# A change to a kernel

A Trainium2 kernel in raw Bass. Each change is traced through the code before it is run; then its result is given, and at the end why.

## The inputs

From the reference program:

~~~python
D_MODEL = 1024
BATCH = 1
SEQ = 256
DEPTH = 2
CHUNK = 64
Q_BLOCK = 128
N_MEM = 256
H_A = 4
DQK_A = 64
DV_A = 2 * DQK_A
H_B = 4
DH_B = 64
LEFT_CHUNKS = 8
REL_MAX = 128
H_C = 4
DH_C = 64
H_IDX = 8
D_IDX = 64
TOPK_MAX = 256
D_MIX = H_A * DV_A + H_B * DH_B + H_C * DH_C
SPLITS = (H_A * 2 * DQK_A, H_A * 2 * DQK_A, H_A * DV_A,
          H_B * DH_B, H_B * DH_B, H_B * DH_B,
          H_C * DH_C, H_C * DH_C, H_C * DH_C,
          H_IDX * D_IDX, D_IDX, H_IDX)
N_IN = sum(SPLITS)
H_X = 4
DH_X = D_MODEL // H_X
D_FF = 2816
N_EXPERTS = 8
TOP_K = 2
D_FF_E = 3584
ALPHA = (2.0 * DEPTH) ** 0.25
BETA = (8.0 * DEPTH) ** -0.25
LN_EPS = 1e-5
RMS_EPS = 1e-6
NEG_INF = -1e30
kernel_name = "hybrid_chunk_causal_diff_band_dsa_moe_encoder"
_drawn_inputs = setup_inputs
def setup_inputs(seed: int = 0) -> dict:
    key = jax.random.key(seed)
    ks = jax.random.split(key, 27)
    def nrm(k, shape, scale):
        return jax.random.normal(k, shape, jnp.float32) * scale
    n_dense = (DEPTH + 1) // 2
    n_moe = DEPTH // 2
    return {
        'x': nrm(ks[0], (BATCH, SEQ, D_MODEL), 1.0),
        'mem': nrm(ks[1], (BATCH, N_MEM, D_MODEL), 1.0),
        'w_in': nrm(ks[2], (DEPTH, D_MODEL, N_IN), D_MODEL ** -0.5),
        'lam_q1': nrm(ks[3], (DEPTH, DQK_A), 0.1),
        'lam_k1': nrm(ks[4], (DEPTH, DQK_A), 0.1),
        'lam_q2': nrm(ks[5], (DEPTH, DQK_A), 0.1),
        'lam_k2': nrm(ks[6], (DEPTH, DQK_A), 0.1),
        'diff_norm_g': 1.0 + nrm(ks[7], (DEPTH, DV_A), 0.02),
        'rel_bias': nrm(ks[8], (DEPTH, H_B, 2 * REL_MAX + 1), 0.1),
        'w_out': nrm(ks[9], (DEPTH, D_MIX, D_MODEL), D_MIX ** -0.5 * BETA),
        'ln1_g': 1.0 + nrm(ks[10], (DEPTH, D_MODEL), 0.02),
        'ln1_b': nrm(ks[11], (DEPTH, D_MODEL), 0.02),
        'xattn_wq': nrm(ks[12], (DEPTH, D_MODEL, D_MODEL), D_MODEL ** -0.5),
        'xattn_wk': nrm(ks[13], (DEPTH, D_MODEL, D_MODEL), D_MODEL ** -0.5),
        'xattn_wv': nrm(ks[14], (DEPTH, D_MODEL, D_MODEL), D_MODEL ** -0.5),
        'xattn_wo': nrm(ks[15], (DEPTH, D_MODEL, D_MODEL), D_MODEL ** -0.5 * BETA),
        'ln2_g': 1.0 + nrm(ks[16], (DEPTH, D_MODEL), 0.02),
        'ln2_b': nrm(ks[17], (DEPTH, D_MODEL), 0.02),
        'ffn_w1': nrm(ks[18], (n_dense, D_MODEL, D_FF), D_MODEL ** -0.5),
        'ffn_w3': nrm(ks[19], (n_dense, D_MODEL, D_FF), D_MODEL ** -0.5),
        'ffn_w2': nrm(ks[20], (n_dense, D_FF, D_MODEL), D_FF ** -0.5 * BETA),
        'moe_router': nrm(ks[21], (n_moe, D_MODEL, N_EXPERTS), D_MODEL ** -0.5),
        'moe_w1': nrm(ks[22], (n_moe, N_EXPERTS, D_MODEL, D_FF_E), D_MODEL ** -0.5),
        'moe_w3': nrm(ks[23], (n_moe, N_EXPERTS, D_MODEL, D_FF_E), D_MODEL ** -0.5),
        'moe_w2': nrm(ks[24], (n_moe, N_EXPERTS, D_FF_E, D_MODEL), D_FF_E ** -0.5 * BETA),
        'ln3_g': 1.0 + nrm(ks[25], (DEPTH, D_MODEL), 0.02),
        'ln3_b': nrm(ks[26], (DEPTH, D_MODEL), 0.02),
    }
def setup_inputs(seed=0):
    import zlib
    import numpy as np
    out = dict(_drawn_inputs(seed))
    spreads = {}
    factors = {'diff_norm_g': 5.533, 'rel_bias': 7.602}
    for name, (base, spread) in spreads.items():
        noise = np.random.default_rng([zlib.crc32(name.encode()), seed]).standard_normal(out[name].shape)
        drawn = base * np.exp(spread * noise) if base else spread * noise
        out[name] = __import__('jax').numpy.asarray(drawn.astype(out[name].dtype))
    for name, factor in factors.items():
        out[name] = (out[name] * factor).astype(out[name].dtype)
    return out
~~~

## The kernel

This version passes the check below. Parts that the changes do not touch are left out, as marked.

~~~python
import math
from contextlib import ExitStack
import numpy as np
import concourse.bass as bass
from concourse import mybir
P = 128
F32 = mybir.dt.float32
F32R = mybir.dt.float32r
BF16 = mybir.dt.bfloat16
I32 = mybir.dt.int32
ALU = mybir.AluOpType
ACT = mybir.ActivationFunctionType
# ... lines 13 to 28 left out
    def __init__(self, sem, per_layer, step=1):
        self.sem, self.per_layer, self.step = sem, per_layer, step
# ... lines 31 to 36 left out
        self.eng, self.sem, self.n = eng, sem, 0
# ... lines 38 to 110 left out
at = PLAN.index(("tile", "KX3", "a"))
PLANS[0] = [x for x in PLANS[0][:at] + PLANS[0][at + 1:at + 5] + PLANS[0][at:at + 1] + PLANS[0][at + 5:]]
INNER = [("ahead", "KX2", "a")]
STEPS_DONE = [(x, layer) for plan, layer in ((PLANS[0], 0), (INNER, 0), (PLANS[1], 1)) for x in plan]
TILES = [(x[1], layer + (x[0] == "ahead")) for x, layer in STEPS_DONE if x[0] in ("tile", "ahead", "sums")]
TILE_NO = {tile: i for i, tile in enumerate(TILES)}
FOUR = {"OA0": 4, "OA1": 5, "TC1": 4, "YA1": 4, "TX2": 4, "HX2": 4, "HT2": 4, "HF2": 4,
        "TC2": 5, "YB1": 5, "TX3": 5, "HX3": 5, "HT3": 5, "HF3": 5}
BANK = {}
for tile in TILES:
    if tile in (("HT2", 0), ("HT3", 0)):
        BANK[tile] = 5 if tile[0] == "HT2" else 0
    elif tile[0] in FOUR and tile not in (("HF2", 1), ("HF3", 1)):
        BANK[tile] = FOUR[tile[0]]
    else:
        BANK[tile] = 6 + sum(b >= 6 for b in BANK.values()) % 2
EARLIER = {tile: [t for t in TILES[:i] if BANK[t] == BANK[tile]][-1:] for i, tile in enumerate(TILES)}
LAST = {x[1]: "v" if x[2] == "s" else x[2] for x in PLAN + PLANS[1] if x[0] == "tile"}
TAKEN_NO = {tile: sum(LAST[t[0]] == LAST[tile[0]] for t in TILES[:i + 1]) for i, tile in enumerate(TILES)}
# ... lines 130 to 136 left out
SLOTS = 3
def through(group):
    return GROUPS.index("C0" if group == "B0" else group) + 1
def hybrid_encoder(nc, x, mem, w_in, lam_q1, lam_k1, lam_q2, lam_k2, diff_norm_g, rel_bias, w_out,
                   ln1_g, ln1_b, xattn_wq, xattn_wk, xattn_wv, xattn_wo, ln2_g, ln2_b,
                   ffn_w1, ffn_w3, ffn_w2, moe_router, moe_w1, moe_w3, moe_w2, ln3_g, ln3_b, out):
    _, SEQ, D = x.shape
    N_MEM = mem.shape[1]
    DEPTH = w_in.shape[0]
    N_IN = w_in.shape[2]
    D_FF = ffn_w1.shape[2]
    N_EXPERTS, D_FF_E = moe_w1.shape[1], moe_w1.shape[3]
    KT = D // P
    TB = SEQ // P
    ALPHA = (2.0 * DEPTH) ** 0.25
    assert (SEQ, N_MEM, D, TB, KT, DEPTH) == (256, 256, 1024, 2, 8, 2)
# ... lines 153 to 170 left out
    PAIRS = D_FF // (2 * P)
    assert PAIRS % 2 == 1 and PAIRS * 2 * P == D_FF
    FFN = len(PIECES[0])
    INSIDE = FFN + 3 * PAIRS - 1
    FFN_LAST = INSIDE + len(PIECES[1])
    BEGINS = [0, INSIDE, FFN_LAST + 1]
    PIECE_NO = {piece: begin + i for begin, part in zip(BEGINS, PIECES) for i, piece in enumerate(part)}
# ... lines 178 to 180 left out
    REFILL = {(ends(name, layer) if (name, layer) != ("KX2", 1) else name, layer): g
              for (name, layer), g in PIECE_NO.items()}
    ALL = BEGINS[2] + len(PIECES[2])
    EXTRA = (2 * SEQ - 1) // (P + 1)
    assert EXTRA == 3 and TB == 2
    with ExitStack() as ctx:
        def sb(name, shape, dt=F32):
            return ctx.enter_context(nc.sbuf_tensor(name, shape, dt))
        def sem(name):
            return ctx.enter_context(nc.semaphore(name))
        PS = ctx.enter_context(nc.psum_tensor("PS", [P, 8, 512], F32))
        floats = {}
        arena_at = 0
        for name, n in (("RAW", SLOTS * PIECE), ("SPH", SLOTS * PIECE), ("SPL", SLOTS * PIECE),
                        ("QK", M_ALL * SEQ), ("VN", TB * D), ("KX", KT * N_MEM), ("VX", TB * D),
                        ("XTH", KT * SEQ), ("XTL", KT * SEQ), ("YMH", KT * N_MEM), ("YML", KT * N_MEM),
                        ("E", 3072), ("PT", 3072), ("H", TB * D),
# ... lines 198 to 203 left out
        def over(name, shape, dt=F32, region=None, at=0):
            return nc.alloc_sbuf_tensor_at(name, shape, dt, offset=arena_base + 4 * (floats[region or name] + at))
        RAW = over("RAW", [P, SLOTS * PIECE])
        SPH = over("SPH", [P, SLOTS * PIECE], F32R)
        SPL = over("SPL", [P, SLOTS * PIECE], F32R)
        QK = over("QK", [P, M_ALL, SEQ])
        H = over("H", [P, TB, D])
        N = sb("N", [P, TB, D])
        VN = over("VN", [P, TB, D])
        KX = over("KX", [P, KT, N_MEM])
        VX = over("VX", [P, TB, D])
        XTH = over("XTH", [P, KT, SEQ], F32R)
        XTL = over("XTL", [P, KT, SEQ], F32R)
        YMH = over("YMH", [P, KT, N_MEM], F32R)
        YML = over("YML", [P, KT, N_MEM], F32R)
        E = over("E", [P, 3072])
        PT = over("PT", [P, 3072])
        WI = sb("WI", [P, TB, H_IDX])
        GB = sb("GB", [P, 2, D])
        gb_at = nc.sbuf_base - 4 * 2 * D
        HK = over("HK", [P, 2, H_B, P])
# ... lines 225 to 248 left out
        wi_turned = PT[:, 0:SEQ]
# ... lines 250 to 257 left out
        EV = {
            "A0": E[:, 0:1024].rearrange("p (h k) -> p h k", k=P),
            "A1": E[:, 1024:3072].rearrange("p (h k) -> p h k", k=2 * P),
            "B0": E[:, 0:512].rearrange("p (h k) -> p h k", k=P),
            "C0": E[:, 512:1024].rearrange("p (h k) -> p h k", k=P),
            "B1": E[:, 1024:2048].rearrange("p (h k) -> p h k", k=2 * P),
            "C1": E[:, 2048:3072].rearrange("p (h k) -> p h k", k=2 * P),
            "X0": E[:, 0:1024].rearrange("p (h k) -> p h k", k=2 * P),
            "X1": E[:, 1024:2048].rearrange("p (h k) -> p h k", k=2 * P),
        }
        DOT = {1: E[:, 1024:3072].rearrange("p (h k) -> p h k", k=2 * P),
               0: E[:, 0:1024].rearrange("p (h k) -> p h k", k=P)}
# ... lines 270 to 293 left out
        def tile_bank(name, layer):
            return PS[:, BANK[name, layer], :]
# ... lines 296 to 304 left out
        S3H = {"a": SPH[:, second_free], "b": over("S3bh", [P, PIECE], F32R, "E")[:]}
        S3L = {"a": SPL[:, second_free], "b": over("S3bl", [P, PIECE], F32R, "PT", 1024)[:]}
        S2H = {"a": over("S2ah", [P, PIECE], F32R, "H")[:], "b": over("S2bh", [P, PIECE], F32R, "E", PIECE)[:]}
# ... lines 308 to 311 left out
        XGH = over("XGH", [P, KT, PAIR * P], F32R, "XTH")
        XGL = over("XGL", [P, KT, PAIR * P], F32R, "XTL")
# ... lines 314 to 317 left out
        LASTH, LASTL = [over(f"LAST{x}", [P, FE], F32R, f"XT{x}")[:] for x in "HL"]
        small_at = turned_at + 2 * FE
        small = over("small", [P, 2 * FE], F32, "RAW", small_at)
        SIL, HID = small[:, 0:FE], small[:, FE:2 * FE]
        ONES = over("ONES", [P, TB, PAIR * P], F32, "RAW", PIECE)
        ONET = over("ONET", [P, PAIR, TB, P], F32R, "RAW", small_at + 2 * FE)
        YH = over("YH", [P, HALF], F32R, "RAW", small_at + 2 * FE + PAIR * TB * P)[:]
        YL = over("YL", [P, HALF], F32R, "RAW", small_at + 2 * FE + PAIR * TB * P + HALF)[:]
# ... lines 326 to 331 stand in the diff
        iota_s = sb("iota_s", [P, 2 * P])
        before = sb("before", [P, P])
        ones = sb("ones", [P, P])
        router = sb("router", [P, KT, N_EXPERTS])
        logit = over("logit", [P, TB, 16], F32, "RAW", tables_at)
        best = over("best", [P, TB, 8], F32, "RAW", tables_at + 32)
# ... lines 338 to 401 left out
        rows_done = Signal(sem("rows_done"), 2)
        acc_ready = Signal(sem("acc_ready"), 16)
        sum_done = Signal(sem("sum_done"), 12)
        var_ready = Signal(sem("var_ready"), 8)
        rstd_ready = Signal(sem("rstd_ready"), 8)
        norm_done = Signal(sem("norm_done"), 6)
# ... lines 408 to 413 stand in the diff
        ffn_lo = sem("ffn_lo")
        ffn_down = sem("ffn_down")
        ffn_first_rows = sem("ffn_first_rows")
        def by_place(name):
            return {c: sem(f"{name}_{c}") for c in "ab"}
        loaded1, loaded3, loaded2 = by_place("loaded1"), by_place("loaded3"), by_place("loaded2")
# ... lines 420 to 474 left out
        def used(eng, g):
# ... lines 476 to 482 left out
            p, part = (g - FFN + 1) // 3, (g - FFN + 1) % 3
            if g == FFN_LAST:
                eng.wait_ge(ffn_down, PAIRS)
            elif g == FFN:
                eng.wait_ge(ffn_g, 1)
            elif g == FFN + 1:
                eng.wait_ge(ffn_u, 1)
            elif part == 0:
                eng.wait_ge(ffn_g, p + 1)
            elif part == 1:
                eng.wait_ge(ffn_down, p)
            else:
                eng.wait_ge(ffn_u, p + 1)
# ... lines 496 to 509 left out
        def _(sp):
            for b in range(TB):
                sp.dma_start(N[:, b, :], x[0, b * P:(b + 1) * P, :]).then_inc(s_x, 16)
            def small_rows():
                for b in range(TB):
                    sp.dma_start(E[:, b * D:(b + 1) * D], mem[0, b * P:(b + 1) * P, :]).then_inc(s_mem, 16)
                sp.wait_ge(rows_blank, 1)
                for i, (gg, bb) in enumerate([(ln3_g, ln3_b), (ln1_g, ln1_b), (ln2_g, ln2_b)]):
                    r = i * 2 * KT
                    first, layers = (KT, 1) if i == 0 else (0, DEPTH)
                    for rows, src in ((rows_g, gg), (rows_b, bb)):
                        sp.dma_start(rows[r + first:r + 2 * KT, :],
# ... lines 522 to 525 left out
            def layer_pieces(part):
# ... lines 527 to 530 left out
                for name, layer in PIECES[part]:
# ... lines 532 to 691 left out
        def _(pe):
            mm = pe.matmul
            def turn(dst, src, n=P):
                return pe.transpose(dst, src, iden[0:n, 0:n])
            def mm3(dst, wh, wl, xh, xl, start, stop):
                mm(dst, wh, xh, start=start, stop=False)
                mm(dst, wh, xl, start=False, stop=False)
                return mm(dst, wl, xh, start=False, stop=stop)
# ... lines 700 to 723 left out
            def taken(name, layer):
                who = LAST[name]
                pe.wait_ge(tile_taken[who], TAKEN_NO[name, layer])
# ... lines 727 to 750 left out
            def fold():
                pe.wait_ge(fold_ready, 1)
                mm(PS[:, 5, 64:64 + 2 * N_EXPERTS], ones[:], folds[:], start=True, stop=True).then_inc(fold_made, 1)
# ... lines 754 to 767 left out
            def project_small(g, layer):
                bank = begin("KI", layer)
                WH, WL = [w[:, 0:KT * P].rearrange("p (t n) -> p t n", t=KT) for w in parts(g)]
# ... lines 771 to 782 left out
            def project_turned(name, g, XH, XL, layer):
                bank = begin(name, layer)
                WH, WL = [by_tiles(w) for w in parts(g)]
# ... lines 786 to 794 left out
            def rows_product(dsts, g, XH, XL):
                WH, WL = [by_tiles(w) for w in parts(g)]
# ... lines 797 to 806 left out
            def accumulate(name, layer):
# ... lines 808 to 810 left out
                WH, WL = [by_half(w) for w in parts(PIECE_NO[name, layer])]
                first = j % 2 * (KT // 2)
# ... lines 813 to 902 left out
            def scores_x(b, layer):
                if b == 0:
                    taken(ends("KX3", layer), layer)
                group_free(f"X{b}", layer)
                for h in range(H_X):
                    if b == 0:
                        taken(f"QX{h}", layer)
                    for c in range(2):
                        last = mm(score(f"X{b}", h), QK[:, 2 * h + c, b * P:(b + 1) * P], KX[:, 2 * h + c, :],
# ... lines 912 to 926 left out
            def values_a(b, layer):
# ... lines 928 to 931 left out
                for name in ["VA0", "VA1"] + halves:
                    taken(name, layer)
                for h in range(H_A):
                    for k, part in enumerate(halves):
                        last = mm(bank[:, h * P:(h + 1) * P], PTV[part][:, h, :], VN[:, k, h * P:(h + 1) * P],
                                  start=(k == 0), stop=(k == len(halves) - 1))
                ready(last)
            def values_bc(b, layer):
                bank = begin(f"OBC{b}", layer)
                for name in ["VC"] + (["TB0", "TC0"] if b == 0 else ["TB1", "TB2", "TC1", "TC2"]):
                    taken(name, layer)
                for g, off in (("B", 512), ("C", 768)):
                    halves = [f"T{g}0"] if b == 0 else [f"T{g}1", f"T{g}2"]
                    for h in range(4):
                        c = off - 512 + h * 64
                        for k, part in enumerate(halves):
                            last = mm(bank[:, c:c + 64], PTV[part][:, h, :],
# ... lines 949 to 951 left out
            def values_x(h, layer):
                if h == 0:
                    for name in ("TX2", "TX3", "VX2", "VX3"):
                        taken(name, layer)
                bank = begin(f"OX{h}", layer)
                for c in range(2):
                    for k in range(2):
                        last = mm(bank[:, c * SEQ:(c + 1) * SEQ], VX[:, k, (2 * h + c) * P:(2 * h + c + 1) * P],
# ... lines 960 to 968 left out
            def tile(name, layer):
# ... lines 970 to 982 left out
                elif kind in ("QI", "QA", "KA", "QB", "KB", "QC", "KC", "QX"):
                    project_turned(name, g, XTH, XTL, layer)
                elif kind == "VX":
                    project_rows(name, g, YMH, YML, layer)
                elif kind[0] == "V":
                    project_rows(name, g, XTH, XTL, layer)
# ... lines 989 to 1001 left out
            def body(layer):
                pe.wait_ge(ffn_hidden, layer * PAIRS)
# ... lines 1004 to 1020 left out
            def feed_forward():
                FIRST_FFN = FFN
                def up(slot, split, bank, signal, first=False):
                    pe.wait_ge(lo_done, split)
                    r = slice(slot * PIECE, (slot + 1) * PIECE)
                    WH, WL = by_tiles(SPH[:, r]), by_tiles(SPL[:, r])
                    for m in range(2):
                        c = slice(m * P, (m + 1) * P)
# ... lines 1029 to 1036 stand in the diff
                    pe.wait_ge(ffn_lo, made_)
                    r = slice(slot * PIECE, (slot + 1) * PIECE)
                    WH, WL = by_rows(SPH[:, r]), by_rows(SPL[:, r])
                    for b in range(TB):
                        for f in range(2):
                            for half in range(2):
                                c = slice(half * HALF, (half + 1) * HALF)
                                q = slice(b * P, (b + 1) * P)
                                last = mm3(PS[:, 2 * half + b, :], FHH[:, f, q], FHL[:, f, q], WH[:, f, c],
                                           WL[:, f, c], first and f == 0, final and f == 1)
                        if final and b == 0:
# ... lines 1048 to 1067 stand in the diff
            def mixture():
                pe.wait_ge(chosen_done, 1)
                mm(PS[:, 5, 0:8], before[:], chosen[:, 0, :], start=True, stop=True)
                mm(PS[:, 5, 8:16], before[:], chosen[:, 1, :], start=True, stop=False)
                mm(PS[:, 5, 8:16], ones[:], chosen[:, 0, :], start=False, stop=True).then_inc(rank_ready, 1)
                mm(PS[:, 1, 0:8], ones[:], chosen[:, 0, :], start=True, stop=False)
                mm(PS[:, 1, 0:8], ones[:], chosen[:, 1, :], start=False, stop=True).then_inc(count_ready, 1)
                pe.wait_ge(rank_done, 1)
                pe.wait_ge(rows_hi, TB)
                def gather(m, part, k, width=PAIR * P):
                    rows = HRH if part == 0 else HRL
                    if part == 0:
                        pe.wait_ge(one_done, m + 1)
                        after(pe, silu_done, k)
                    for q, bank in enumerate(GATHER_BANKS):
                        if part == 1:
                            pe.wait_ge(gather_hi, m * 4 + (q + 1))
                        for t in range(2):
                            c = slice((2 * q + t) * P, (2 * q + t + 1) * P)
                            for b in range(TB):
                                last = mm(PS[:, bank, t * 2 * P:t * 2 * P + width], rows[:, b, c], ONE[:, b, 0:width],
                                          start=(b == 0), stop=(b == 1))
                        last.then_inc(gather_ready, 1)
                def up(c, which, k, x, fresh_lo=None):
                    after(pe, (lo1 if which == 0 else lo3)[c], k + 1)
                    if c == "a":
                        after(pe, silu_done if which == 0 else hidden_done, k)
                    WH, WL = (S1H, S1L) if which == 0 else (S3H, S3L)
                    WH, WL = [w[c].rearrange("p (t n) -> p t n", t=KT // 2) for w in (WH, WL)]
                    dst = PS[:, 2 + 2 * which, :]
                    ts = range(KT // 2) if c == "a" else range(KT // 2, KT)
                    s = slice(x * P, (x + 1) * P)
                    for i, t in enumerate(ts):
                        mm(dst, XGH[:, t, s], WH[:, i, :], start=(t == 0), stop=False)
                        mm(dst, XGH[:, t, s], WL[:, i, :], start=False, stop=False)
                    if fresh_lo is not None:
                        pe.wait_ge(gather_lo, fresh_lo)
                    for i, t in enumerate(ts):
                        last = mm(dst, XGL[:, t, s], WH[:, i, :], start=False, stop=(t == KT - 1))
                    last.then_inc((g_ready if which == 0 else u_ready)[c], 1)
# ... lines 1108 to 1113 left out
                def last_down(k, n):
                    after(pe, turned_done, k + 1)
                    for half in range(2):
                        q = slice(half * HALF, (half + 1) * HALF)
                        for c in "ab":
                            if half == 0:
                                after(pe, lo2[c], k + 1)
                            WH, WL = by_rows(S1H[c]), by_rows(S1L[c])
                            for f in range(2):
                                r = slice((f if c == "a" else 2 + f) * P, (f + 1 if c == "a" else 3 + f) * P)
                                last = mm3(PS[:, half, :], LASTH[:, r], LASTL[:, r], WH[:, f, q], WL[:, f, q],
                                           False, c == "b" and f == 1)
                        last.then_inc(w2_used["ab"[half]], 1)
                def down(c, k, n, first, final, earlier=True):
                    after(pe, lo2[c], k + 1)
                    if c == "a":
                        after(pe, turned_done, k + 1)
                        if first and earlier:
                            pe.wait_ge(y_lo, n * 2)
                    WH, WL = by_rows(S2H[c]), by_rows(S2L[c])
                    for f in range(2):
                        block = f if c == "a" else 2 + f
                        r = slice(block * P, (block + 1) * P)
                        for half in range(2):
                            q = slice(half * HALF, (half + 1) * HALF)
                            last = mm3(PS[:, half, :], HTH[:, r], HTL[:, r], WH[:, f, q], WL[:, f, q],
                                       first and block == 0, final and block == 3)
                    last.then_inc(w2_used[c], 1)
                def scatter(n, m, x, i, last_step=False):
# ... lines 1143 to 1149 left out
                    for k, part in enumerate(y_parts(half, last_step)):
                        last = mm(scatter_bank(i, last_step), ONET[:, x, b, :], part, start=(k == 0), stop=(k == 1))
# ... lines 1152 to 1160 left out
                def expert(n, m, x, earlier, next_gather=None, besides=None, final=False):
# ... lines 1162 to 1166 left out
                    up("a", 0, k0, x, m * 4 + 4 if x == 0 else None)
                    if earlier:
                        turn_hidden(k0 - 1)
                    up("b", 0, k0, x)
                    up("a", 1, k0, x)
                    up("b", 1, k0, x)
# ... lines 1173 to 1176 left out
                    up("a", 0, k, x)
                    turn_hidden(k - 1)
                    up("b", 0, k, x)
# ... lines 1180 to 1182 left out
                    up("a", 1, k, x)
                    up("b", 1, k, x)
# ... lines 1185 to 1288 left out
        def _(act):
            a = nc.scalar
            act.sem_inc(silu_done, 1)
            def high(dst, src):
                return a.activation(dst, src, ACT.Copy)
            def split(g):
                act.wait_ge(raw_loaded[g % SLOTS], 16 * (g // SLOTS + 1))
                if g >= SLOTS:
                    used(act, g - SLOTS)
                if is_small(g):
                    for dst, src in zip(small_places(SPH, g), small_raw(g)):
                        last = high(dst, src)
                else:
                    last = high(cut(SPH, g), cut(RAW, g))
                last.then_inc(hi_done, 1)
            split(0)
# ... lines 1305 to 1318 left out
            def turned(kind, layer):
                def affine(k):
                    name = f"{kind}{k}"
                    act.wait_ge(tile_ready, TILE_NO[name, layer] + 1)
                    for t in range(2):
                        last = a.activation(TURN[k][:, t * SEQ:(t + 1) * SEQ],
                                            tile_bank(name, layer)[:, t * SEQ:(t + 1) * SEQ],
# ... lines 1326 to 1339 left out
            def take(name, layer):
# ... lines 1341 to 1346 left out
                a.activation(dst, src, ACT.Copy).then_inc(tile_taken["a"], 1)
            def take_high(name, layer):
                act.wait_ge(tile_ready, TILE_NO[name, layer] + 1)
                dst, _, src = split_places(name, layer)
                if name[:2] == "YA":
                    last = a.activation(dst, src, ACT.Copy, scale=gain[:, bass.ds(layer, 1)])
                else:
                    last = a.activation(dst, src, ACT.Copy)
                last.then_inc(part_hi.sem, 1)
            def exps(group, layer):
                i = GROUPS.index(group)
# ... lines 1358 to 1371 left out
            def body(layer):
                for step in PLANS[layer]:
                    kind, name = step[0], step[1]
                    piece = (f"{name}{step[2]}", layer) if kind == "acc" else (name, layer + (kind == "ahead"))
                    if piece in PIECE_NO:
                        g = PIECE_NO[piece] + SLOTS - 1
                        if g < ALL:
                            split(g)
                    if kind == "tile":
                        if name[:2] in NORM_ROW:
                            if name == "HT0" and layer == 0:
                                first_rows()
                                split(1)
# ... lines 1385 to 1407 left out
                    elif kind == "sums" and LAST[name] == "a":
                        act.wait_ge(tile_ready, TILE_NO[name, layer] + 1)
                        a.activation(TURN[int(name[2])], tile_bank(name, layer), ACT.Copy).then_inc(tile_taken["a"], 1)
            def feed_forward():
                def split_ring(slot, loads, held, uses):
                    act.wait_ge(raw_loaded[slot], loads)
                    act.wait_ge(held, uses)
# ... lines 1415 to 1443 stand in the diff
                split(BEGINS[2] + 1)
            def mixture():
                def split2(c, k, last_step=False):
                    act.wait_ge(loaded2[c], (k + 1) * 16)
                    if last_step:
# ... lines 1449 to 1464 left out
                def silu(k):
                    after(act, g_ready["b"], k + 1)
                    after(act, hidden_done, k)
                    a.activation(SIL, PS[:, 2, :], ACT.Silu).then_inc(silu_done, 1)
# ... lines 1469 to 1515 left out
                def pair(p, first=False, final=False, besides=None):
                    expert(p * PAIR, p, 0, not first)
# ... lines 1518 to 1521 left out
                for b in range(TB):
                    last = a.activation(N[:, b, :], H[:, b, :], ACT.Copy, scale=ALPHA)
                last.then_inc(total_begun, 1)
                act.wait_ge(total_begun, 1)
                pair(0, first=True)
# ... lines 1527 to 1548 left out
        def _(dve):
# ... lines 1550 to 1558 left out
            def split(g):
                dve.wait_ge(hi_done, g + 1)
                if is_small(g):
                    for dst, src, hi in zip(small_places(SPL, g), small_raw(g), small_places(SPH, g)):
                        last = low(dst, src, hi)
                else:
                    last = low(cut(SPL, g), cut(RAW, g), cut(SPH, g))
                last.then_inc(lo_done, 1)
# ... lines 1567 to 1575 left out
            def first_rows():
                for k in range(KT // 2):
                    part_hi.wait(dve, 0, PARTED.index(f"HT{k}") + 1)
# ... lines 1579 to 1583 left out
            def tables():
# ... lines 1585 to 1603 left out
                v.tensor_scalar(tail[:, P:2 * P], maskI[t8, 0:P], PT[t8, 2 * P + R - 1:2 * P + R], None,
                                ALU.add).then_inc(tail_done, 1)
# ... lines 1606 to 1617 left out
            def turned(kind, layer):
# ... lines 1619 to 1627 left out
                def split_rows(k):
                    name = f"{kind}{k}"
                    part_hi.wait(dve, layer, PARTED.index(name) + 1)
# ... lines 1631 to 1651 left out
            def take_low(name, layer):
                part_hi.wait(dve, layer, PARTED.index(name) + 1)
# ... lines 1654 to 1691 left out
            def maxima(group, layer):
# ... lines 1693 to 1699 left out
                v.tensor_scalar(nmx[:, i, 0:n], mx[:, i, 0:n], -(SCALE_X if group[0] == "X" else SCALE), None,
                                ALU.mult).then_inc(max_done.sem, 1)
# ... lines 1702 to 1718 left out
            def rows_a(b, layer):
# ... lines 1720 to 1724 left out
                v.tensor_tensor(rows, heads(tile_bank(name, layer)), r0, ALU.mult).then_inc(tile_taken["v"], 1)
# ... lines 1726 to 1752 left out
            def variance(o, b):
                o.link(v.bn_aggr(mv[:, b, :], st[:, b].rearrange("p c s -> p (c s)")))
                v.tensor_scalar(var[:, b:b + 1], mv[:, b, 1:2], LN_EPS, None, ALU.add).then_inc(var_ready.sem, 1)
# ... lines 1756 to 1759 left out
            def normalise(z, b, which, layer):
                rstd_ready.wait(dve, layer, 3 + 2 * which + b)
                v.tensor_scalar(N[:, b, :], z[:, b, :], mv[:, b, 0:1], rstd[:, b:b + 1], ALU.subtract, ALU.mult
                                ).then_inc(norm_done.sem, 1)
            def residual_sum(half, b, first, layer):
                z = H[:, b, half * HALF:(half + 1) * HALF]
                v.scalar_tensor_tensor(out=z, in0=z, scalar=ALPHA, in1=PS[:, 2 * half + b, :], op0=ALU.mult,
                                       op1=ALU.add).then_inc(sum_done.sem, 1)
            def residual_rows(o, which, layer):
                norm_done.wait(dve, layer, 2 * which + 2)
                gb_loaded.wait(dve, layer, which + 1)
                for b in range(TB):
                    o.link(v.tensor_tensor(H[:, b, :], N[:, b, :], GB[:, 0, :], ALU.mult))
                o.link(v.tensor_tensor(H[:, 0, :], H[:, 0, :], GB[:, 1, :], ALU.add))
                v.tensor_tensor(H[:, 1, :], H[:, 1, :], GB[:, 1, :], ALU.add).then_inc(resid_done.sem, 1)
# ... lines 1775 to 1785 left out
            def scaled_rows(b):
                o.link(v.scalar_tensor_tensor(out=N[:, b, :], in0=H[:, b, :], scalar=mv[:, b, 0:1], in1=GB[:, 0, :],
                                              op0=ALU.subtract, op1=ALU.mult))
# ... lines 1789 to 1792 left out
            def normalise_probs(b, layer):
# ... lines 1794 to 1796 left out
                v.tensor_tensor(EV[group], EV[group], r, ALU.mult).then_inc(probs_ready.sem, 1)
# ... lines 1798 to 1803 left out
            def body(layer):
                for step in PLANS[layer]:
                    kind, name = step[0], step[1]
                    piece = (f"{name}{step[2]}", layer) if kind == "acc" else (name, layer + (kind == "ahead"))
                    if piece in REFILL:
                        g = REFILL[piece] + SLOTS - 1
                        if g < ALL:
                            split(g)
                    if kind == "tile":
                        if name[:2] in NORM_ROW:
                            if name == "HT0" and layer == 0:
                                first_rows()
                                split(1)
# ... lines 1817 to 1861 left out
                    elif kind == "fold" and name == 0:
                        dve.wait_ge(s_router, 16)
                        for dst, columns in ((shift, LB), (router, LG)):
                            by_expert = columns[:, 5, :].rearrange("p (t u) -> p t u", u=1).to_broadcast([P, KT, N_EXPERTS])
                            o.link(v.tensor_tensor(dst[:], router[:], by_expert, ALU.mult))
                        v.tensor_reduce(folds[:, 0:N_EXPERTS], router[:].rearrange("p t e -> p e t"), AX, ALU.add)
                        v.tensor_reduce(folds[:, N_EXPERTS:], shift[:].rearrange("p t e -> p e t"), AX, ALU.add
                                        ).then_inc(fold_ready, 1)
                    elif kind == "sums":
                        if name == "HF1":
                            dve.wait_ge(fold_made, 1)
                            o.link(v.tensor_scalar(folded[:, 0:N_EXPERTS], PS[:, 5, 64:72], -1.0, None, ALU.mult))
# ... lines 1874 to 1878 left out
                            scaled_rows(1)
                    elif kind == "residual":
                        residual_rows(o, name, layer)
            def feed_forward(layer):
                o = Order(dve, order_ffn)
                def split_ring(slot, made_):
# ... lines 1885 to 1908 stand in the diff
                split(BEGINS[2])
                for b in range(TB):
                    if b == 0:
                        dve.wait_ge(ffn_first_rows, 1)
                    else:
                        dve.wait_ge(ffn_down, PAIRS)
# ... lines 1915 to 1921 left out
                split(BEGINS[2] + 1)
            def mixture(layer):
                o = Order(dve, order_moe)
                def split2(c, k, last_step=False):
                    dve.wait_ge(hi2[c], k + 1)
                    WH, WL = (S1H, S1L) if last_step else (S2H, S2L)
                    low(WL[c], R2[c][:], WH[c]).then_inc(lo2[c], 1)
                EIGHT = slice(0, N_EXPERTS)
                for b in range(TB):
                    dve.wait_ge(router_ready, b + 1)
                    o.link(v.scalar_tensor_tensor(out=gtmp[:, b, :], in0=folded[:, EIGHT], scalar=mv[:, b, 0:1],
                                                  in1=PS[:, 4 + b, EIGHT], op0=ALU.mult, op1=ALU.add))
                    rstd_ready.wait(dve, layer, 5 + b)
                    o.link(v.scalar_tensor_tensor(out=logit[:, b, EIGHT], in0=gtmp[:, b, :], scalar=rstd[:, b:b + 1],
                                                  in1=folded[:, N_EXPERTS:], op0=ALU.mult, op1=ALU.add))
# ... lines 1937 to 1946 left out
                def gates():
                    dve.wait_ge(exp2_done, 1)
                    o.link(v.tensor_scalar(gw[:, :, 2:3], gw[:, :, 1:2], 1.0, None, ALU.add))
                    o.link(v.reciprocal(gw[:, :, 2:3], gw[:, :, 2:3]))
                    o.link(v.tensor_tensor(gw[:, :, 3:4], gw[:, :, 1:2], gw[:, :, 2:3], ALU.mult))
                    for b in range(TB):
                        o.link(v.tensor_tensor(gate[:, b, :], chosen[:, b, :], gtmp[:, b, :], ALU.subtract))
                        o.link(v.tensor_scalar(gtmp[:, b, :], gtmp[:, b, :], gw[:, b, 2:3], None, ALU.mult))
                        o.link(v.scalar_tensor_tensor(out=gate[:, b, :], in0=gate[:, b, :], scalar=gw[:, b, 3:4],
                                                      in1=gtmp[:, b, :], op0=ALU.mult, op1=ALU.add))
                for b in range(TB):
                    v.scalar_tensor_tensor(out=H[:, b, :], in0=N[:, b, :], scalar=rstd[:, b:b + 1], in1=GB[:, 1, :],
                                           op0=ALU.mult, op1=ALU.add).then_inc(rows_ready, 1)
# ... lines 1960 to 1963 left out
                def list_full():
                    o.link(v.tensor_reduce(full[:, 3:4], ctmp[:], AX, ALU.add))
                    o.link(v.tensor_scalar(ctmp[:], ctmp[:], -64.0, 64.0, ALU.mult, ALU.add))
                    o.link(v.tensor_tensor(cand[:], ctmp[:], iota_s[0:1, EIGHT], ALU.add))
                    for j in range(EXTRA):
                        o.link(v.tensor_reduce(full[:, j:j + 1], cand[:], AX, ALU.min))
                        o.link(v.tensor_scalar(ctmp[:], cand[:], full[:, j:j + 1], 64.0, ALU.is_equal, ALU.mult))
                        o.link(v.tensor_tensor(cand[:], cand[:], ctmp[:], ALU.add))
# ... lines 1972 to 1975 left out
                def one_rows(m, experts, base):
                    after(dve, gather_ready, m * 8)
                    after(dve, onet_ready, m)
                    for x, e in enumerate(experts):
                        for b in range(TB):
                            last = v.tensor_scalar(ONE[:, b, x * P:(x + 1) * P], iota_s[:, base:base + P],
                                                   pick(rank, e, b), pick(chosen, e, b), ALU.is_equal, ALU.mult)
# ... lines 1983 to 1988 left out
                def hidden(k):
# ... lines 1990 to 1992 left out
                    v.tensor_tensor(HID, SIL, PS[:, 4, :], ALU.mult).then_inc(hidden_done, 1)
# ... lines 1994 to 1997 left out
                def add_rows(e, n, i, last_step=False):
# ... lines 1999 to 2001 left out
                    v.scalar_tensor_tensor(out=z, in0=scatter_bank(i, last_step), scalar=pick(gate, e, b), in1=z,
                                           op0=ALU.mult, op1=ALU.add).then_inc(scatter_done, 1)
# ... lines 2004 to 2093 left out
                for b in range(TB):
                    rstd_ready.wait(dve, layer, 7 + b)
                    v.scalar_tensor_tensor(out=H[:, b, :], in0=H[:, b, :], scalar=rstd[:, b:b + 1],
                                           in1=GB[:, 1, :], op0=ALU.mult, op1=ALU.add).then_inc(out_ready, 1)
# ... lines 2098 to 2121 left out
~~~

## The check

Each version is built for the chip and then run in the instruction-level simulator with its race detector on. The run must end, and the outputs must be finite and agree with the reference within bounds. A version can fail by a data race, a semaphore race, a deadlock, NaN or inf, wrong values, a read of memory that it has not written, or a refusal by the build. The simulator fills memory that was never written with NaN and refuses most reads of bytes that still belong to an earlier tile.

## Change 1, to the kernel above

~~~diff
--- before.py
+++ after.py
@@ -326,6 +326,11 @@
         assert small_at + 2560 == SLOTS * PIECE
         tables_at = small_at + 1536
         FSIL = E[:, 0:512]
+        FG = E[:, 2048:2560].rearrange("p (m t) -> p m t", m=2)
+        FU = E[:, 2560:3072].rearrange("p (m t) -> p m t", m=2)
+        XT = over("XT", [P, 2, KT, SEQ], F32R, "XTH")
+        def ffn_parts(bank):
+            return [PS[:, bank:bank + 3:2, part * SEQ:(part + 1) * SEQ] for part in range(2)]
         FHID = E[:, 512:1024]
         FHH = over("FHH", [P, 2, SEQ], F32R, "E", 1024)
         FHL = over("FHL", [P, 2, SEQ], F32R, "E", 1536)
@@ -408,6 +413,9 @@
         resid_done = Signal(sem("resid_done"), 3)
         ffn_g = sem("ffn_g")
         ffn_silu = sem("ffn_silu")
+        ffn_gate = sem("ffn_gate")
+        ffn_up = sem("ffn_up")
+        ffn_half = sem("ffn_half")
         ffn_u = sem("ffn_u")
         ffn_hidden = sem("ffn_hidden")
         ffn_hi = sem("ffn_hi")
@@ -1029,8 +1037,9 @@
                         for t in range(KT):
                             if first and m == 0:
                                 fresh(8, t, 0)
-                            last = mm3(PS[:, bank, m * SEQ:(m + 1) * SEQ], WH[:, t, c], WL[:, t, c],
-                                       XTH[:, t, :], XTL[:, t, :], t == 0, t == KT - 1)
+                            mm(PS[:, bank + 2 * m, 0:SEQ], WL[:, t, c], XTH[:, t, :], start=(t == 0), stop=False)
+                            last = mm(PS[:, bank + 2 * m, :].rearrange("p (k s) -> p k s", k=2), WH[:, t, c],
+                                      XT[:, :, t, :], start=False, stop=(t == KT - 1))
                     last.then_inc(signal, 1)
                 def down(slot, split, made_, first=False, final=False):
                     pe.wait_ge(lo_done, split)
@@ -1048,20 +1057,25 @@
                             last.then_inc(ffn_first_rows, 1)
                     last.then_inc(ffn_down, 1)
                 taken("HF2", 0)
+                for bank in (6, 7):
+                    taken(*[t for t in TILES[:TILES.index(("KX2", 1))] if BANK[t] == bank][-1])
                 g = FIRST_FFN
                 up(g % SLOTS, g + 1, 4, ffn_g, first=True)
                 up((g + 1) % SLOTS, g + 2, 5, ffn_u)
-                pe.wait_ge(ffn_silu, 1)
+                pe.wait_ge(ffn_gate, 1)
                 up((g + 2) % SLOTS, g + 3, 4, ffn_g)
                 down((g + 3) % SLOTS, g + 4, 1, first=True)
-                pe.wait_ge(ffn_hidden, 1)
+                pe.wait_ge(ffn_up, 1)
                 up((g + 4) % SLOTS, g + 5, 5, ffn_u)
                 with pe.Fori(2, PAIRS) as p:
-                    pe.wait_ge(ffn_silu, p)
+                    pe.wait_ge(ffn_gate, p)
                     up((g + 2) % SLOTS, p * 3 + g, 4, ffn_g)
                     down((g + 3) % SLOTS, p * 3 + (g + 1), p)
-                    pe.wait_ge(ffn_hidden, p)
+                    pe.wait_ge(ffn_up, p)
                     up((g + 4) % SLOTS, p * 3 + (g + 2), 5, ffn_u)
+                pe.wait_ge(ffn_gate, PAIRS)
+                if BANK["KX2", 1] == 7:
+                    pe.wait_ge(ffn_up, PAIRS)
                 tile("KX2", 1)
                 g = FFN_LAST
                 down(g % SLOTS, g + 1, PAIRS, final=True)
@@ -1415,29 +1429,43 @@
                     r = slice(slot * PIECE, (slot + 1) * PIECE)
                     high(SPH[:, r], RAW[:, r]).then_inc(hi_done, 1)
                 def silu(p):
+                    act.wait_ge(ffn_gate, p + 1)
+                    act.wait_ge(ffn_hidden, p)
+                    a.activation(FSIL, FG.rearrange("p m t -> p (m t)"), ACT.Silu).then_inc(ffn_silu, 1)
+                def gate_half(p):
                     act.wait_ge(ffn_g, p + 1)
+                    act.wait_ge(ffn_silu, p)
+                    a.activation(FG, ffn_parts(4)[1], ACT.Copy).then_inc(ffn_half, 1)
+                def up_half(p):
+                    act.wait_ge(ffn_u, p + 1)
                     act.wait_ge(ffn_hidden, p)
-                    a.activation(FSIL, PS[:, 4, :], ACT.Silu).then_inc(ffn_silu, 1)
+                    a.activation(FU, ffn_parts(5)[1], ACT.Copy).then_inc(ffn_half, 1)
                 def split_hidden(p):
                     act.wait_ge(ffn_hidden, p + 1)
                     act.wait_ge(ffn_down, p)
                     high(FHH[:].rearrange("p f t -> p (f t)"), FHID).then_inc(ffn_hi, 1)
                 g = FFN
                 split(g + 2)
+                gate_half(0)
+                split(g + 3)
                 silu(0)
-                split(g + 3)
+                up_half(0)
                 split_hidden(0)
                 split(g + 4)
                 first = [16 * ((g + 2 + i) // SLOTS + 1) for i in range(3)]
                 with act.Fori(1, PAIRS - 1) as p:
+                    gate_half(p)
+                    split_ring((g + 2) % SLOTS, p * 16 + first[0], ffn_g, p + 1)
                     silu(p)
-                    split_ring((g + 2) % SLOTS, p * 16 + first[0], ffn_g, p + 1)
                     split_ring((g + 3) % SLOTS, p * 16 + first[1], ffn_down, p)
+                    up_half(p)
                     split_hidden(p)
                     split_ring((g + 4) % SLOTS, p * 16 + first[2], ffn_u, p + 1)
+                gate_half(PAIRS - 1)
+                split(INSIDE)
                 silu(PAIRS - 1)
-                split(INSIDE)
                 split(FFN_LAST)
+                up_half(PAIRS - 1)
                 split_hidden(PAIRS - 1)
                 split(BEGINS[2])
                 take("KX2", 1)
@@ -1885,24 +1913,34 @@
                     dve.wait_ge(hi_done, made_)
                     r = slice(slot * PIECE, (slot + 1) * PIECE)
                     low(SPL[:, r], RAW[:, r], SPH[:, r]).then_inc(lo_done, 1)
+                def gate_sum(p):
+                    first, second = ffn_parts(4)
+                    dve.wait_ge(ffn_half, p * 2 + 1)
+                    v.tensor_tensor(FG, FG, first, ALU.add).then_inc(ffn_gate, 1)
                 def hidden(p):
+                    first, second = ffn_parts(5)
+                    dve.wait_ge(ffn_half, p * 2 + 2)
+                    v.tensor_tensor(FU, FU, first, ALU.add).then_inc(ffn_up, 1)
+                    dve.wait_ge(ffn_up, p + 1)
                     dve.wait_ge(ffn_silu, p + 1)
-                    dve.wait_ge(ffn_u, p + 1)
                     dve.wait_ge(ffn_lo, p)
-                    v.tensor_tensor(FHID, FSIL, PS[:, 5, :], ALU.mult).then_inc(ffn_hidden, 1)
+                    v.tensor_tensor(FHID, FSIL, FU.rearrange("p m t -> p (m t)"), ALU.mult).then_inc(ffn_hidden, 1)
                     dve.wait_ge(ffn_hi, p + 1)
                     low(FHL[:].rearrange("p f t -> p (f t)"), FHID, FHH[:].rearrange("p f t -> p (f t)")
                         ).then_inc(ffn_lo, 1)
                 g = FFN
+                gate_sum(0)
                 split(g + 2)
                 split(g + 3)
                 hidden(0)
                 split(g + 4)
                 with dve.Fori(1, PAIRS - 1) as p:
+                    gate_sum(p)
                     split_ring((g + 2) % SLOTS, p * 3 + (g + 3))
                     split_ring((g + 3) % SLOTS, p * 3 + (g + 4))
                     hidden(p)
                     split_ring((g + 4) % SLOTS, p * 3 + (g + 5))
+                gate_sum(PAIRS - 1)
                 split(INSIDE)
                 split(FFN_LAST)
                 hidden(PAIRS - 1)
~~~

### Trace

1. Hunks in order.
- Hunk 1 adds `FG` = `E[:, 2048:2560]`, `FU` = `E[:, 2560:3072]`, a float32r alias `XT` [P, 2, 8, 256] at region "XTH", and `ffn_parts(bank)`.
- Hunk 2 adds semaphores `ffn_gate`, `ffn_up`, `ffn_half`.
- Hunk 3 replaces `mm3` in `up` by two matmuls into banks `bank + 2 * m`: 4 and 6 for the gate, 5 and 7 for up.
- Hunk 4 adds `taken` waits for banks 6 and 7, swaps the PE waits to `ffn_gate` and `ffn_up`, and adds waits before `tile("KX2", 1)`.
- Hunk 5 adds ScalarE `gate_half` and `up_half`; `silu` reads `FG`.
- Hunk 6 adds VectorE `gate_sum`; `hidden` sums into `FU`.

2. Shapes and `XT`. `PAIRS` = 2816 // 256 = 11. `PS[:, 4:7:2, 0:256]` is banks 4 and 6, shape [P, 2, 256], equal to `FG`. "XTH" and "XTL" are consecutive in the arena list, 2048 floats each, so `XT[:, 0]` covers `XTH` and `XT[:, 1]` covers `XTL`, if the offset lines left out pack them without a gap. The bytes are written under the names `XTH` and `XTL`. `XGH`, `LASTH` and `FHH` use the same `over` aliasing, though each is probably also written under its own name; how a read through a second name is treated is not printed. The wait `fresh(8, t, 0)` stays ahead of both matmuls.

3. Written-bits of the new matmuls. At t = 0 the first matmul has `start=True` and writes columns 0:256 of bank 4. The Trainium skill, "PSUM — Partial Sum Buffer", states that such a matmul clears the bits of the whole bank on the written quadrants, and that a later matmul without the flag adds where the bit is set and overwrites where it is clear. The second matmul, `start=False`, covers 512 columns: it adds WH·XTH onto 0:256 and overwrites 256:512 with WH·XTL. For t = 1 to 7 both halves accumulate. Part 0 holds WL·XH + WH·XH, part 1 holds WH·XL, and their sum equals the three terms of `mm3`. Each m has its own bank, so no start clears another group. The output is 512 columns, one bank.

4. Layout. `FG` flattened as "(m t)" matches the old `PS[:, 4, :]` with m·256 + t. Each new `tensor_tensor` has one PSUM input and one SBUF input, which is legal. `activation` Copy from PSUM to SBUF in float32 is legal.

5. Gate chain, p = 0, 5, 10. PE raises `ffn_g` to p + 1. `gate_half(p)` waits `ffn_g` ≥ p + 1 and `ffn_silu` ≥ p, so `silu(p - 1)` has finished reading `FG`. ScalarE order is gate_half, up_half per trip, so `ffn_half` reaches 2p + 1 after `gate_half(p)` and 2p + 2 after `up_half(p)`: 1, 2; 11, 12; 21, 22. One engine with a strict queue raises it. Can `up_half(p)` be in flight when the wait for 2p + 1 is evaluated, so that either increment meets it? `silu(p)` lies between them and waits `ffn_gate` ≥ p + 1, which `gate_sum(p)` raises only after its wait passed. For 2p + 2: `gate_half(p + 1)` follows `split_hidden(p)`, which waits `ffn_hidden` ≥ p + 1, raised after the wait in `hidden(p)`. Both waits are met by one increment only.

6. Bank collisions. ScalarE reads part 1 of banks 4 and 6, VectorE reads part 0 after `ffn_half`, so they never overlap. The next gate `up` (pair p) waits `ffn_gate` ≥ p, raised by `gate_sum(p - 1)`, which follows `gate_half(p - 1)`. Banks 5 and 7 have the same chain through `ffn_up`. `down` uses banks 0 to 3.

7. SBUF reuse. `gate_sum(p)` updates `FG` after `gate_half(p)`; `silu(p)` reads it after `ffn_gate`. `FSIL` is rewritten after `ffn_hidden` ≥ p. `FU` is rewritten by `up_half(p)` after `ffn_hidden` ≥ p. The same-engine read of `FU` in `hidden` is closed by `dve.wait_ge(ffn_up, p + 1)`. The removed `dve.wait_ge(ffn_u, p + 1)` is carried by `up_half`. `FHID` is rewritten after `ffn_lo` ≥ p, which follows `ffn_hi`, as before.

8. First writes to `E[:, 2048:3072]`. Earlier users are `EV["A1"]`, `EV["C1"]`, `DOT[1]`, from the self-attention of layer 0; `X0` and `X1` end at 2048. `gate_half(0)` waits `ffn_g` ≥ 1, a PE increment that depends on `XTH` after two normalisations, downstream of those readers. Later users (`S2H["b"]`, layer 1 attention) come after the final `down`, which waits `ffn_lo` ≥ 11.

9. Deadlock, trip p. PE order: G(p), D(p - 1), U(p), with `lo_done` waits 3p + g, 3p + g + 1, 3p + g + 2. ScalarE trip p: `gate_half` needs G(p); the first `split_ring` needs G(p); `silu` needs `gate_sum(p)`, first in the VectorE trip; the second ring needs `ffn_down` ≥ p; `up_half` needs U(p). U(p) needs `ffn_up` ≥ p and the last VectorE split of trip p - 1, both before `gate_sum(p)`. VectorE reaches `hidden(p)` after two splits that ScalarE issues before `up_half(p)`. G(p + 1) needs split 3p + g + 3 and `ffn_gate` ≥ p + 1, both early. Prologue: `split(g + 3)` waits `ffn_g` ≥ 1, `split(g + 4)` waits `ffn_u` ≥ 1; `gate_sum(0)` precedes the VectorE `split(g + 2)` and needs only ScalarE `split(g + 2)` and G(0), which needs piece g, split earlier. No cycle forms.

10. Epilogue. `pe.wait_ge(ffn_gate, 11)` needs `gate_half(10)`, which needs G(10) and `ffn_silu` ≥ 10. If KX2 sits in bank 7, `ffn_up` ≥ 11 needs `up_half(10)` after `split(INSIDE)` and `split(FFN_LAST)`. `INSIDE` = FFN + 32; `used(FFN + 29)` gives p = 10, part 0, `ffn_g` ≥ 11. With `len(PIECES[1])` = 1, `used(FFN + 30)` gives part 1, `ffn_down` ≥ 10, met in the last PE trip. Neither needs KX2. The load waits on the sync queue are left out, and their semaphores are unchanged. KX2 writes bank 6 or 7 only after both readers finish.

11. Banks 6 and 7 at entry. Every tile before ("KX2", 1) in `TILES` belongs to `PLANS[0]`; the last per bank is waited with `taken`, using `LAST` and `TAKEN_NO`. Any use of banks 6 and 7 outside `TILES`, such as score groups, is in lines left out. Bank 5 at entry has the old waits. The router products of the mixture and the layer 1 tiles of `PLANS[1]` follow the final `down`, which follows `hidden(10)`.

12. Weighing. The arithmetic matches `mm3`, the counts close on first, middle and last trips, and no wait cycle appears. The riskiest new accesses are the PE writes to banks 6 and 7, closed by the `for bank in (6, 7): taken(...)` loop and by `pe.wait_ge(ffn_gate, PAIRS)` with the bank 7 wait, and the read through `XT`, ordered by `fresh(8, t, 0)`. The forecast is a pass.

Verdict before the run: it passes the check (chance of passing: 70 in 100).

### Result

The version read memory that it had not written, or went out of bounds.

~~~text
RuntimeError: Attempt to read data for sbuf tensor XT_94 (id: 76) accessed memory that's potentially conflicting with
  - XTH_57 (line 205, 
~~~

## Trying a fix

The message, cut after `line 205`, refuses a read of `XT_94`: its bytes conflict with `XTH_57`, the tensor made by `over` under the name "XTH". The normalised rows are written as `XTH` and `XTL`, and the second matmul in `up` is the first to read them as `XT[:, :, t, :]`. Nothing writes under the name `XT`, so no wait can make that read legal. The line `XT = over("XT", ...)` set it off; step 2 left this point open. A repair has to put writer and reader on one tensor while keeping the 512-column operand. Making `XTH` and `XTL` the two halves of `XT`, at their definition, covers every writer at once. `FG` and `FU` are slices of `E` and are written under that name, so they need no change.

~~~diff
--- before.py
+++ after.py
@@ -213,6 +213,6 @@
         KX = over("KX", [P, KT, N_MEM])
         VX = over("VX", [P, TB, D])
-        XTH = over("XTH", [P, KT, SEQ], F32R)
-        XTL = over("XTL", [P, KT, SEQ], F32R)
+        XT = over("XT", [P, 2, KT, SEQ], F32R, "XTH")
+        XTH, XTL = XT[:, 0, :, :], XT[:, 1, :, :]
         YMH = over("YMH", [P, KT, N_MEM], F32R)
         YML = over("YML", [P, KT, N_MEM], F32R)
@@ -329,5 +329,4 @@
         FG = E[:, 2048:2560].rearrange("p (m t) -> p m t", m=2)
         FU = E[:, 2560:3072].rearrange("p (m t) -> p m t", m=2)
-        XT = over("XT", [P, 2, KT, SEQ], F32R, "XTH")
         def ffn_parts(bank):
             return [PS[:, bank:bank + 3:2, part * SEQ:(part + 1) * SEQ] for part in range(2)]
~~~

Every write through `XTH` or `XTL` now belongs to `XT`, so the wide matmul reads bytes of its own tensor. The total space is unchanged: 2 times 2048 floats, at the same start, if the arena packs the two regions in list order, as is likely. New risks are a left-out use of `XTH` that needs a tensor handle rather than a view, and a PSUM or ordering fault that the first refusal hid. Both look smaller than the chance of a pass. Chance of passing: 80 in 100.

The patched version stopped with an error in the simulator.

~~~text
RuntimeError: I-3093: start=False matmul into PS accumulates into some of its elements and overwrites others (their has_written bits differ): an earlier matmul of the group wrote a different footprint
~~~

### A second try, on top of the first

The first fault is gone: the refusal of `XT_94` no longer appears, and a second fault behind it now shows. The message names no bank, but its pattern fits `up` at t = 0. The narrow matmul into `PS[:, bank + 2 * m, 0:SEQ]` has `start=True`, clears the bits of the bank and sets those of columns 0 to 255. The wide matmul with `start=False` then covers 512 columns: it accumulates onto 0 to 255 and overwrites 256 to 511. Step 3 relied on exactly that mix, which the simulator refuses. The pair of lines that change 1 put in place of `mm3` set it off. A repair can open each group with its widest footprint: at t = 0 the wide matmul goes first with the start flag, and the narrow one follows. For later t the narrow one stays first, so a wide one closes the group.

~~~diff
--- before.py
+++ after.py
@@ -1037,7 +1037,10 @@
                             if first and m == 0:
                                 fresh(8, t, 0)
-                            mm(PS[:, bank + 2 * m, 0:SEQ], WL[:, t, c], XTH[:, t, :], start=(t == 0), stop=False)
+                            if t > 0:
+                                mm(PS[:, bank + 2 * m, 0:SEQ], WL[:, t, c], XTH[:, t, :], start=False, stop=False)
                             last = mm(PS[:, bank + 2 * m, :].rearrange("p (k s) -> p k s", k=2), WH[:, t, c],
-                                      XT[:, :, t, :], start=False, stop=(t == KT - 1))
+                                      XT[:, :, t, :], start=(t == 0), stop=(t == KT - 1))
+                            if t == 0:
+                                mm(PS[:, bank + 2 * m, 0:SEQ], WL[:, t, c], XTH[:, t, :], start=False, stop=False)
                     last.then_inc(signal, 1)
                 def down(slot, split, made_, first=False, final=False):
~~~

The opening matmul sets the bits of all 512 columns, so each of the 15 matmuls after it in a group finds one uniform state and accumulates. The sum is still WH·XH + WL·XH in the first half and WH·XL in the second. The last matmul is wide, so `ffn_g` and `ffn_u` still mark the end of the group. No wait moves. What remains is a later fault that this stop hid, such as a race on banks 6 and 7 or at `KX2`. Chance of passing: 83 in 100.

The patched version passed the check.

The run confirms that the two patches together pass; the patched version was not run on a chip. They remove what the check refused and add no wait. Neither mends a fault of the chip's result: the first puts the same bytes under one tensor name, and the second reorders two matmuls at t = 0 that add up to the same terms. They give up nothing of the change: the 512-column matmul and the separate banks stay. The first try guessed that the arena packs the two regions in list order; the pass fits that. Putting the wide matmul first at every t would also open the group rightly.

## Why change 1 failed

Two rules decide the case. The first is printed in the check: most reads of bytes that still belong to an earlier tile, here the tensor `XTH`, are refused. `fresh(8, t, 0)` orders the read of `XT` but does not change the owner. Before the change `mm3` read `XTH[:, t, :]` and `XTL[:, t, :]` under the names that wrote them.

The second comes from the run after the first patch: the simulator refused here a `start=False` matmul whose output elements did not all have the same written-bit. Before the change the three matmuls of `mm3` wrote one footprint, `PS[:, bank, m * SEQ:(m + 1) * SEQ]`, so the group never met both states at once. The two widths of `up` are accepted once the 512-column one opens the group.

Neither message concerns a missing wait. By the Trainium skill, "PSUM — Partial Sum Buffer", such a matmul adds where the bit is set and overwrites where it is clear, element by element, which is the sum that the change intended. The read through `XT` addresses the intended bytes if the offset lines left out pack "XTH" and "XTL" without a gap.

On a chip. Only the checker objects to this; by the code and the pages no harm to the result on a chip follows (not run).

The trace in hindsight. Step 2 came close to the first fault and left it open: it said that the treatment of a read through a second name "is not printed". The check does print it: the simulator "refuses most reads of bytes that still belong to an earlier tile". The same step noted that `FHH` and similar aliases are probably written under their own names (`high(FHH[:]...)` in `split_hidden` does so), so the analogy did not cover `XT`. Step 12 then counted that read as "ordered by `fresh(8, t, 0)`", taking ordering for ownership. Its forecast of a pass was wrong, and its list of the riskiest accesses left out the mixed matmul of step 3.

Step 3 described the second fault exactly, adding onto 0:256 and overwriting 256:512 in one matmul, and judged it only by what the chip does. The check as printed does not list that refusal, and the second run showed it; a group whose matmuls differ in width was still the place to doubt. The pass of the patched version bears out the counts of steps 5 and 10, which the first two runs had stopped too early to test.

To carry over. When a change adds a new `alloc_sbuf_tensor_at` name over bytes that existing tensors already hold, find the instruction that writes under the new name before its first read; if there is none, the simulator refuses most such reads, whatever semaphores order them. When the matmuls of one PSUM group differ in width, see that each `start=False` matmul finds the written-bits of its output all set or all clear, for instance by opening the group with a matmul that covers every element of it: in this kernel the simulator refused a matmul that would add to some elements and overwrite others, even where the chip gives the intended sum.
